# A change to a kernel

A Trainium2 kernel in Tile. Each change is traced through the code before it is run; then its result is given, and at the end why.

## The inputs

From the reference program:

~~~python
D_MODEL = 1024
BATCH = 1
SEQ = 512
DEPTH = 2
GRID_W = 64
N_MIXERS = 4
GROUP_WIDTH = D_MODEL // N_MIXERS
HEAD_DIM = 64
Q_BLOCK = 128
EPS = 1e-6
NA_HEADS = GROUP_WIDTH // HEAD_DIM
NA_WIN_ROWS = 8
NA_WIN_COLS = 16
DIFF_HEADS = GROUP_WIDTH // HEAD_DIM
DIFF_QK_DIM = HEAD_DIM // 2
DIFF_V_DIM = HEAD_DIM
GQA_HEADS = GROUP_WIDTH // HEAD_DIM
GQA_KV_HEADS = GQA_HEADS // 2
ROPE_THETA = 10000.0
MLA_HEADS = GROUP_WIDTH // HEAD_DIM
MLA_Q_LORA = GROUP_WIDTH
MLA_KV_LORA = GROUP_WIDTH // 2
MLA_NOPE_DIM = HEAD_DIM
MLA_ROPE_DIM = HEAD_DIM // 2
MLA_V_DIM = HEAD_DIM
D_FF = -(-8 * D_MODEL // (3 * 256)) * 256
IN_SIZES = (
    NA_HEADS * HEAD_DIM, NA_HEADS * HEAD_DIM, NA_HEADS * HEAD_DIM,
    DIFF_HEADS * 2 * DIFF_QK_DIM, DIFF_HEADS * 2 * DIFF_QK_DIM, DIFF_HEADS * DIFF_V_DIM,
    GQA_HEADS * HEAD_DIM, GQA_KV_HEADS * HEAD_DIM, GQA_KV_HEADS * HEAD_DIM,
    MLA_Q_LORA, MLA_KV_LORA, MLA_ROPE_DIM,
)
IN_WIDTH = sum(IN_SIZES)
def setup_inputs(seed: int = 0) -> dict:
    key = jax.random.key(seed)
    ks = jax.random.split(key, 21)
    def normal(k, shape, scale):
        return scale * jax.random.normal(k, shape, jnp.float32)
    def gain(k, shape):
        return 1.0 + normal(k, shape, 0.05)
    return {
        "x": normal(ks[0], (BATCH, SEQ, D_MODEL), 1.0),
        "pre_mix_norm": gain(ks[1], (DEPTH, D_MODEL)),
        "w_in": normal(ks[2], (DEPTH, D_MODEL, IN_WIDTH), D_MODEL ** -0.5),
        "na_rel_bias": normal(ks[3], (DEPTH, NA_HEADS, 2 * NA_WIN_ROWS - 1, 2 * NA_WIN_COLS - 1), 0.1),
        "diff_lambda_q1": normal(ks[4], (DEPTH, DIFF_QK_DIM), 0.1),
        "diff_lambda_k1": normal(ks[5], (DEPTH, DIFF_QK_DIM), 0.1),
        "diff_lambda_q2": normal(ks[6], (DEPTH, DIFF_QK_DIM), 0.1),
        "diff_lambda_k2": normal(ks[7], (DEPTH, DIFF_QK_DIM), 0.1),
        "diff_subln": gain(ks[8], (DEPTH, DIFF_V_DIM)),
        "gqa_q_norm": gain(ks[9], (DEPTH, HEAD_DIM)),
        "gqa_k_norm": gain(ks[10], (DEPTH, HEAD_DIM)),
        "mla_q_norm": gain(ks[11], (DEPTH, MLA_Q_LORA)),
        "mla_kv_norm": gain(ks[12], (DEPTH, MLA_KV_LORA)),
        "mla_w_uq": normal(ks[13], (DEPTH, MLA_Q_LORA, MLA_HEADS * (MLA_NOPE_DIM + MLA_ROPE_DIM)), MLA_Q_LORA ** -0.5),
        "mla_w_ukv": normal(ks[14], (DEPTH, MLA_KV_LORA, MLA_HEADS * (MLA_NOPE_DIM + MLA_V_DIM)), MLA_KV_LORA ** -0.5),
        "w_o": normal(ks[15], (DEPTH, MIX_WIDTH, D_MODEL), MIX_WIDTH ** -0.5),
        "post_mix_norm": gain(ks[16], (DEPTH, D_MODEL)),
        "pre_ffn_norm": gain(ks[17], (DEPTH, D_MODEL)),
        "ffn_w_gate_up": normal(ks[18], (DEPTH, D_MODEL, 2 * D_FF), D_MODEL ** -0.5),
        "ffn_w_down": normal(ks[19], (DEPTH, D_FF, D_MODEL), D_FF ** -0.5),
        "post_ffn_norm": gain(ks[20], (DEPTH, D_MODEL)),
    }
def setup_inputs(seed=0):
    import zlib
    import numpy as np
    out = dict(_drawn_inputs(seed))
    spreads = {}
    factors = {'na_rel_bias': 3.024,
     'diff_lambda_q2': 15.057,
     'gqa_q_norm': 8.0,
     'gqa_k_norm': 8.0,
     'mla_q_norm': 7.344,
     'mla_kv_norm': 4.343,
     'diff_lambda_q1': 2.822}
    for name, (base, spread) in spreads.items():
        noise = np.random.default_rng([zlib.crc32(name.encode()), seed]).standard_normal(out[name].shape)
        drawn = base * np.exp(spread * noise) if base else spread * noise
        out[name] = __import__('jax').numpy.asarray(drawn.astype(out[name].dtype))
    for name, factor in factors.items():
        out[name] = (out[name] * factor).astype(out[name].dtype)
    return out
~~~

## The kernel

This version passes the check below. Parts that the changes do not touch are left out, as marked.

~~~python
import math
from contextlib import ExitStack
import concourse.bass as bass
import concourse.tile as tile
from concourse import mybir
from concourse.masks import make_identity
from concourse._compat import with_exitstack
F32 = mybir.dt.float32
F32R = mybir.dt.float32r
AF = mybir.ActivationFunctionType
ALU = mybir.AluOpType
AX = mybir.AxisListType
P = 128
S = 512
D = 1024
DEPTH = 2
EPS = 1e-6
NT = S // P
ND = D // P
NF = 2816 // P
CH = 1024
ATTN_SCALE = 64 ** -0.5
DIFF_SCALE = 32 ** -0.5
MLA_SCALE = 96 ** -0.5
NA_K0 = (0, 64, 192, 256)
@with_exitstack
def encoder_kernel(
    ctx: ExitStack,
    tc: tile.TileContext,
    x, win_f, win_v, win_g, win_m, wuq, wukv, wo, wgu, wdn, nrm, natab, alibi,
    gqw, mlw, subw, lamv, cosg, sing, cosk, sink, cosq, sinq, out,
):
    nc = tc.nc
    V, A, G, PE, SP = nc.vector, nc.scalar, nc.gpsimd, nc.tensor, nc.sync
    const = ctx.enter_context(tc.tile_pool(name="const", bufs=1))
    wp = ctx.enter_context(tc.tile_pool(name="wp", bufs=1))
    gp = ctx.enter_context(tc.tile_pool(name="gp", bufs=1))
    sm = ctx.enter_context(tc.tile_pool(name="sm", bufs=1))
    ps = ctx.enter_context(tc.tile_pool(name="ps", bufs=1, space=bass.MemoryType.PSUM))
    PSB = {"mm": 3, "sc": 2, "tp": 2, "av": 1}
    def bank(tag):
        return ps.tile([P, 512], F32, name=f"ps_{tag}", tag=tag, bufs=PSB[tag])
    def small(n, tag, bufs=8):
        return sm.tile([P, n], F32, name=tag, tag=tag, bufs=bufs)
    ident = const.tile([P, P], F32, name="ident")
    make_identity(nc, ident)
    mhalf = const.tile([P, 8], F32, name="mhalf")
    V.memset(mhalf, -0.5)
    bones = const.tile([P, 2], F32, name="bones")
# ... lines 50 to 52 left out
    cosg_t = const.tile([P, NT, 64], F32, name="cosg_t")
    sing_t = const.tile([P, NT, 64], F32, name="sing_t")
    cosk_t = const.tile([P, NT, 32], F32, name="cosk_t")
    sink_t = const.tile([P, NT, 32], F32, name="sink_t")
    xs = gp.tile([P, NT, D], F32, name="xs")
    def load_norm(l, j, w):
        SP.dma_start(w, nrm[l, j])
        return w
    wcnt = [0]
    def load_w(src, n, lo_eng="v"):
        raw = wp.tile([P, CH], F32, name="raw", tag="raw", bufs=2)
        hi = wp.tile([P, CH], F32R, name="whi", tag="whi", bufs=4)
        lo = wp.tile([P, CH], F32R, name="wlo", tag="wlo", bufs=4)
        SP.dma_start(raw[:, :n], src)
        A.activation(hi[:, :n], raw[:, :n], AF.Copy)
        e = G if lo_eng == "g" else V
        e.tensor_tensor(lo[:, :n], raw[:, :n], hi[:, :n].bitcast(F32), ALU.subtract)
        return hi, lo
    def rstd_from(ss, n, inv):
        r = small(n, "rs")
        V.tensor_scalar(r, ss, inv, EPS, ALU.mult, ALU.add)
        o = small(n, "rstd")
        G.tensor_tensor(o, r, mhalf[:, :n], ALU.pow)
        return o
    def rstd_sum(ss):
        st = small(1, "sst")
        V.tensor_tensor(st, ss[:, 0:1], ss[:, 1:2], ALU.add)
        return rstd_from(st, 1, 1.0 / D)
    def split(dst_hi, dst_lo, src, scale=None):
        if scale is None:
            A.activation(dst_hi, src, AF.Copy)
            V.tensor_tensor(dst_lo, src, dst_hi.bitcast(F32), ALU.subtract)
        else:
            A.activation(dst_hi, src, AF.Copy if isinstance(scale, float) else AF.Identity, scale=scale)
            V.scalar_tensor_tensor(dst_lo, src, scale, dst_hi.bitcast(F32), ALU.mult, ALU.subtract)
    def mm3(o, lh, ll, rh, rl, start, stop):
        PE.matmul(o, lh, rh, start=start, stop=False)
        PE.matmul(o, ll, rh, start=False, stop=False)
        PE.matmul(o, lh, rl, start=False, stop=stop)
    def prenorm_tile(t, w, hT_h, hT_l, half):
        ss = small(2, "ss")
        for h in range(2):
            A.activation(half("jk"), xs[:, t, h * 512:(h + 1) * 512], AF.Square, accum_out=ss[:, h:h + 1])
        r = rstd_sum(ss)
        for g in range(2):
            sl = slice(g * 512, (g + 1) * 512)
            xn = half("xn")
            V.scalar_tensor_tensor(xn, xs[:, t, sl], r, w[:, sl], ALU.mult, ALU.mult)
            tp = bank("tp")
            for j in range(4):
                PE.transpose(tp[:, j * P:(j + 1) * P], xn[:, j * P:(j + 1) * P], ident)
            tv = tp.rearrange("p (j q) -> p j q", j=4)
            split(hT_h[:, 4 * g:4 * g + 4, t * P:(t + 1) * P],
                  hT_l[:, 4 * g:4 * g + 4, t * P:(t + 1) * P], tv)
    def postnorm_tile(t, halves, w, half):
        ss = small(2, "ss")
        for h in range(2):
            A.activation(half("jk"), halves[h], AF.Square, accum_out=ss[:, h:h + 1])
        r = rstd_sum(ss)
        for h in range(2):
            sl = slice(h * 512, (h + 1) * 512)
            u = half("u")
            V.scalar_tensor_tensor(u, halves[h], r, w[:, sl], ALU.mult, ALU.mult)
            V.tensor_tensor(xs[:, t, sl], xs[:, t, sl], u, ALU.add)
    def new_hT():
        h = gp.tile([P, ND, S], F32R, name="hT_h", tag="hT_h")
        lo = gp.tile([P, ND, S], F32R, name="hT_l", tag="hT_l")
        return h, lo
    def mixers(l, hT_h, hT_l, ap):
        done = set()
        def stk():
            return ap.tile([P, S], F32R, name="stk", tag="stk", bufs=18)
        def tmp():
            return ap.tile([P, S], F32, name="tmp", tag="tmp", bufs=2)
        def new_mix():
            return ap.tile([P, S], F32, name="mix", tag="mix", bufs=ND)
        def new_p():
            return ap.tile([P, S], F32, name="p", tag="p", bufs=6)
        def new_v(n):
            return ap.tile([P, NT, n, P], F32R, name="v", tag=f"v{n}", bufs=n // 2)
        def new_tab():
            return ap.tile([P, CH], F32, name="tab", tag="tab", bufs=2)
        def proj_feat(src):
            hi, lo = load_w(src, 1024, "g")
            o = bank("mm")
            for d in range(ND):
                sl = slice(d * P, (d + 1) * P)
                mm3(o, hi[:, sl], lo[:, sl], hT_h[:, d, :], hT_l[:, d, :], d == 0, d == ND - 1)
                if d % 2 == 1:
                    yield 1.3
            return o
        def load_tok(src, n, e="g"):
            return [load_w(src[c], 2 * n, e) for c in range(4)]
        def proj_tok(ws, n, t):
            o = bank("mm")
            for d in range(ND):
                hi, lo = ws[d // 2]
                sl = slice((d % 2) * n, (d % 2) * n + n)
                tt = slice(t * P, (t + 1) * P)
                mm3(o[:, :n], hT_h[:, d, tt], hT_l[:, d, tt], hi[:, sl], lo[:, sl], d == 0, d == ND - 1)
                if d % 2 == 1:
                    yield 1.3
            return o
        def hl(src, scale=None):
            h, lo = stk(), stk()
            split(h, lo, src, scale)
            return h, lo
        def cp(dst, src):
            SP.dma_start(dst.bitcast(F32), src.bitcast(F32))
        def put_v(vt, t, src):
            s_ = src.rearrange("p (h c) -> p h c", c=64)
            split(vt[:, t, :, 0:64], vt[:, t, :, 64:128], s_)
        def pair_q(o, scale):
            h, lo = hl(o, scale)
            qa, qb = stk(), stk()
            cp(qa[0:64, :], h[0:64, :])
            cp(qa[64:128, :], lo[0:64, :])
            cp(qb[0:64, :], h[64:128, :])
            cp(qb[64:128, :], lo[64:128, :])
            return qa, qb
        def pair_k(o):
            h, lo = hl(o)
            res = []
            for b in range(2):
                kh, kl = stk(), stk()
                for c in range(2):
                    cp(kh[c * 64:c * 64 + 64, :], h[b * 64:b * 64 + 64, :])
                    cp(kl[c * 64:c * 64 + 64, :], lo[b * 64:b * 64 + 64, :])
                res.append((kh, kl))
            return res
# ... lines 183 to 192 left out
        nlam = small(1, "nlam", 1)
        V.tensor_tensor(nlam, le[:, 1:2], le[:, 0:1], ALU.subtract)
        V.tensor_scalar(nlam, nlam, -lambda_init, None, ALU.add)
        sw = small(1, "sw", 1)
        SP.dma_start(sw, subw[l])
        V.tensor_scalar(sw, sw, 1.0 - lambda_init, None, ALU.mult)
        gw = ap.tile([P, P], F32, name="gw", tag="gw", bufs=1)
        SP.dma_start(gw, gqw[l])
        mw = small(3, "mw", 1)
        SP.dma_start(mw, mlw[l])
        vts = {}
        Q = {}
        K = {}
        def proj_stream():
            def diff_stacks(pr):
                def build(o, scale, lay, dma):
                    if dma:
                        hls = hl(o, scale)
                        res = [stk() for _ in range(4)]
                        for j in range(4):
                            for c in range(4):
                                cp(res[j][32 * c:32 * c + 32, :], hls[lay[c]][32 * j:32 * j + 32, :])
                        return res
                    res = [stk() for _ in range(4)]
                    blk = [[r_[32 * c:32 * c + 32, :] for c in range(4)] for r_ in res]
                    h1, l1 = lay.index(0), lay.index(1)
                    h2, l2 = 3 - lay[::-1].index(0), 3 - lay[::-1].index(1)
                    for j in range(4):
                        A.activation(blk[j][h1], o[32 * j:32 * j + 32, :], AF.Copy, scale=scale)
                        V.scalar_tensor_tensor(blk[j][l1], o[32 * j:32 * j + 32, :], scale, blk[j][h1].bitcast(F32),
                                               ALU.mult, ALU.subtract)
                    for j in range(4):
                        G.tensor_scalar(blk[j][h2], blk[j][h1].bitcast(F32), 1.0, 1.0, ALU.mult, ALU.mult)
                        if j % 2:
                            V.tensor_copy(blk[j][l2], blk[j][l1].bitcast(F32))
                        else:
                            A.activation(blk[j][l2], blk[j][l1].bitcast(F32), AF.Copy)
                    return res
                o = yield from proj_feat(win_f[l, 2 * pr])
                qs = build(o, DIFF_SCALE, (0, 0, 1, 1), pr > 0)
                o = yield from proj_feat(win_f[l, 2 * pr + 1])
                ks = build(o, 1.0, (0, 1, 0, 1), pr > 0)
                for hh in range(2):
                    Q["df", 2 * pr + hh] = qs[2 * hh:2 * hh + 2]
                    K["df", 2 * pr + hh] = ks[2 * hh:2 * hh + 2]
                done.add(f"df{pr}")
            ws = load_tok(win_v[l], 512, "v")
            vts["na"], vts["df"] = new_v(4), new_v(4)
            for t in range(NT):
                o = yield from proj_tok(ws, 512, t)
                put_v(vts["na"], t, o[:, 0:256])
                put_v(vts["df"], t, o[:, 256:512])
            done.add("v")
            yield from diff_stacks(0)
            yield from diff_stacks(1)
            if l == 0:
                SP.dma_start(cosk_t, cosk)
                SP.dma_start(sink_t, sink)
                SP.dma_start(cosg_t, cosg)
                SP.dma_start(sing_t, sing)
            ws = load_tok(win_m[l], 416)
            kr = tmp().rearrange("p (t c) -> p t c", t=NT)
            G.memset(kr[:, :, 0:64], 0.0)
            cn = [new_mix().rearrange("p (t c) -> p t c", t=NT) for _ in range(3)]
            for t in range(NT):
                o = yield from proj_tok(ws, 416, t)
                jk = tmp()
                ss = small(2, "mss")
                A.activation(jk[:, 0:256], o[:, 0:256], AF.Square, accum_out=ss[:, 0:1])
                A.activation(jk[:, 256:384], o[:, 256:384], AF.Square, accum_out=ss[:, 1:2])
                V.tensor_scalar(ss[:, 0:1], ss[:, 0:1], 0.5, None, ALU.mult)
                r = rstd_from(ss, 2, 1.0 / 128)
                for j in range(3):
                    V.tensor_scalar(cn[j][:, t, :], o[:, j * P:(j + 1) * P], r[:, j // 2:j // 2 + 1], None, ALU.mult)
                ks_ = small(32, "kst", 2)
                V.tensor_tensor(kr[:, t, 64:96], o[:, 384:416], cosk_t[:, t, :], ALU.mult)
                V.tensor_tensor(ks_[:, 0:16], o[:, 400:416], sink_t[:, t, 0:16], ALU.mult)
                V.tensor_tensor(ks_[:, 16:32], o[:, 384:400], sink_t[:, t, 16:32], ALU.mult)
                V.tensor_tensor(kr[:, t, 64:96], kr[:, t, 64:96], ks_, ALU.add)
            for pr in range(2):
                o = yield from proj_feat(win_f[l, 4 + 2 * pr])
                qs = pair_q(o, ATTN_SCALE)
                o = yield from proj_feat(win_f[l, 5 + 2 * pr])
                ks = pair_k(o)
                for hh in range(2):
                    Q["na", 2 * pr + hh] = qs[hh]
                    K["na", 2 * pr + hh] = ks[hh]
                done.add(f"na{pr}")
            cT = []
            for j in range(3):
                tp = bank("tp")
                for t in range(NT):
                    PE.transpose(tp[:, t * P:(t + 1) * P], cn[j][:, t, :], ident)
                h, lo = stk(), stk()
                split(h, lo, tp, mw[:, j:j + 1])
                cT.append((h, lo))
                yield 0.5
            tp = bank("tp")
            for t in range(NT):
                PE.transpose(tp[0:96, t * P:(t + 1) * P], kr[:, t, 0:96], ident)
            krs = new_mix().bitcast(F32R)
            split(krs[64:96, :], krs[96:128, :], tp[64:96, :])
            uh, ul = load_w(wuq[l], 1024, "g")
            kh_, kl_ = load_w(wukv[l], 512, "g")
            yield 0.5
            def proj_q(m):
                o = bank("mm")
                for j in range(2):
                    sl = slice((j * 4 + m) * P, (j * 4 + m + 1) * P)
                    mm3(o, uh[:, sl], ul[:, sl], cT[j][0], cT[j][1], j == 0, j == 1)
                return o
            co, si = tmp(), tmp()
            SP.dma_start(co, cosq)
            SP.dma_start(si, sinq)
            o1 = proj_q(2)
            o2 = proj_q(3)
            V.scalar_tensor_tensor(co, o1, MLA_SCALE, co, ALU.mult, ALU.mult)
            V.scalar_tensor_tensor(si, o2, MLA_SCALE, si, ALU.mult, ALU.mult)
            V.tensor_tensor(co, co, si, ALU.add)
            yield 2.6
            qr = (new_mix().bitcast(F32R), new_mix().bitcast(F32R))
            split(qr[0], qr[1], co)
            vts["ml"] = new_v(4)
            for t in range(NT):
                o = bank("mm")
                tt = slice(t * P, (t + 1) * P)
                mm3(o[:, :256], cT[2][0][:, tt], cT[2][1][:, tt], kh_[:, 256:512], kl_[:, 256:512], True, True)
                put_v(vts["ml"], t, o[:, 0:256])
                yield 0.35
            st = [[None] * 4 for _ in range(4)]
            def ml_q(pr):
                o = proj_q(pr)
                for h in (2 * pr, 2 * pr + 1):
                    st[h][0], st[h][1] = stk(), stk()
                    hf = 64 * (h % 2)
                    split(st[h][0][0:64, :], st[h][1][0:64, :], o[hf:hf + 64, :], MLA_SCALE)
                    for i in range(2):
                        cp(st[h][i][64:96, :], qr[i][32 * h:32 * h + 32, :])
                    Q["ml", h] = st[h][0:2]
            def ml_k(pr):
                o = bank("mm")
                sl = slice(pr * P, (pr + 1) * P)
                mm3(o, kh_[:, sl], kl_[:, sl], cT[2][0], cT[2][1], True, True)
                for h in (2 * pr, 2 * pr + 1):
                    st[h][2], st[h][3] = stk(), stk()
                    hf = 64 * (h % 2)
                    split(st[h][2][0:64, :], st[h][3][0:64, :], o[hf:hf + 64, :])
                    for i in range(2):
                        cp(st[h][2 + i][64:96, :], krs[64 + 32 * i:96 + 32 * i, :])
                    K["ml", h] = st[h][2:4]
                done.add(f"ml{pr}")
            for pr in range(2):
                ml_q(pr)
                yield 1.3
                ml_k(pr)
                yield 0.65
            while ("na", 3) not in done:
                yield None
            ws = load_tok(win_g[l], 512)
            vts["gq"] = new_v(2)
            qa_, qb_ = new_tab(), new_tab()
            qk = [v_.rearrange("p (t c) -> p t c", t=NT) for v_ in (qa_[:, 0:S], qa_[:, S:2 * S], qb_[:, 0:S])]
            for t in range(NT):
                o = yield from proj_tok(ws, 512, t)
                jk = tmp()
                A.activation(jk[:, 0:384], o[:, 0:384], AF.Square)
                ss = small(6, "gss")
                V.tensor_reduce(ss, jk[:, 0:384].rearrange("p (a b) -> p a b", a=6), AX.X, ALU.add)
                r = rstd_from(ss, 6, 1.0 / 64)
                nf = tmp()[:, 0:384]
                n = nf.rearrange("p (a b) -> p a b", a=6)
                V.tensor_tensor(n, o[:, 0:384].rearrange("p (a b) -> p a b", a=6),
                                r.rearrange("p (a b) -> p a b", b=1).broadcast_to([P, 6, 64]), ALU.mult)
                put_v(vts["gq"], t, o[:, 384:512])
                for a, b, c in ((0, 4, 0), (4, 6, 64)):
# ... lines 368 to 382 left out
            def tposed(j):
                tp = bank("tp")
                for t in range(NT):
                    PE.transpose(tp[:, t * P:(t + 1) * P], qk[j][:, t, :], ident)
                return tp
# ... lines 388 to 396 left out
        stream = proj_stream()
        def pump(us):
            while us > 0:
                c = next(stream, None)
                if c is None:
                    return
                us -= c
        def need(key):
            while key not in done:
                next(stream)
        def softmax_raw(o, bias, dst):
# ... lines 408 to 411 left out
            else:
                n = bias.shape[-1]
                src, sgn = ap.tile([P, S], F32, name="s", tag="s", bufs=2)[:, :n], -1.0
# ... lines 415 to 421 left out
        def soft_step(hd, qt):
            kind, i = hd["key"]
            q, k = Q[hd["key"]], K[hd["key"]]
            tt = slice(qt * P, (qt + 1) * P)
            p1 = new_p()
            hd["p"].append(p1)
            if kind == "df":
                p2 = ap.tile([P, S], F32, name="p2", tag="p2", bufs=1)
                rs = []
                for s_, p in ((0, p1), (1, p2)):
                    o = bank("sc")
                    PE.matmul(o, q[s_][:, tt], k[s_], start=True, stop=True)
                    rs.append(softmax_raw(o, hd["tab"][:, 384 - P * qt:896 - P * qt], p))
                G.tensor_scalar(p2, p2, rs[1], nlam, ALU.mult, ALU.mult)
                V.scalar_tensor_tensor(p1, p1, rs[0], p2, ALU.mult, ALU.add)
                return
            o = bank("sc")
            b = None
            k0, n = (NA_K0[qt], 256) if kind == "na" else (0, S)
            o, pd = o[:, :n], p1[:, k0:k0 + n]
            if kind == "ml":
                mm3(o, q[0][0:96, tt], q[1][0:96, tt], k[0][0:96, :], k[1][0:96, :], True, True)
            else:
                PE.matmul(o, q[:, tt], k[0][:, k0:k0 + n], start=True, stop=False)
                PE.matmul(o, q[:, tt], k[1][:, k0:k0 + n], start=False, stop=True)
            if kind == "na":
                b = hd["tab"][:, qt * 256:qt * 256 + 256]
                lo, hi = (qt // 2) * P, (qt // 2) * P + 384
                for a0, a1 in ((lo, k0), (k0 + n, hi)):
                    if a1 > a0:
                        G.memset(p1[:, a0:a1], 0.0)
            r = softmax_raw(o, b, pd)
            G.tensor_scalar(pd, pd, r, 1.0, ALU.mult, ALU.mult)
        def key_tiles(u):
            hd, qp, kp = u
            if hd["key"][0] == "na":
                return [qp, qp + 1] if kp == 0 else [qp + 2]
            return [2 * kp, 2 * kp + 1]
        def tp_step(u):
            hd, qp, kp = u
            tp = bank("tp")
            kts = key_tiles(u)
            for k, kt in enumerate(kts):
                for q in range(2):
                    c = (2 * k + q) * P
                    PE.transpose(tp[:, c:c + P], hd["p"][2 * qp + q][:, kt * P:(kt + 1) * P], ident)
            ph = ap.tile([P, S], F32R, name="pTh", tag="pTh", bufs=2)
            pl = ap.tile([P, S], F32R, name="pTl", tag="pTl", bufs=2)
            n = len(kts) * 256
            split(ph[:, :n], pl[:, :n], tp[:, :n])
            hd["pT"][qp, kp] = (ph, pl)
        def av_step(u):
            hd, qp, kp = u
            if qp == 0 and kp == 0:
                hd["av"] = bank("av")
            kind, i = hd["key"]
            vt = vts[kind]
            j = i // 2 if kind == "gq" else i
            o = hd["av"][:, qp * 256:qp * 256 + 256]
            kts = key_tiles(u)
            for k, kt in enumerate(kts):
                for w, pt in enumerate(hd["pT"][qp, kp]):
                    PE.matmul(o, vt[:, kt, j, :], pt[:, k * 256:k * 256 + 256],
                              start=(kp == 0 and k == 0 and w == 0), stop=(kp == 1 and k == len(kts) - 1 and w == 1))
            if qp == 1 and kp == 1:
                fin_step(hd)
        def fin_step(hd):
            up = ap.tile([64, S], F32, name="avu", tag="avu", bufs=1)
            A.activation(up, hd["av"][64:128, :], AF.Copy)
            hf = hd["half"] * 64
            V.tensor_tensor(mix[hd["e"]][hf:hf + 64, :], hd["av"][0:64, :], up, ALU.add)
            if hd["key"][0] == "df" and hd["half"] == 1:
                later.append([1, subln(mix[hd["e"]])])
        def subln(m):
            sq = tmp()
            A.activation(sq, m, AF.Square)
            yield
            o = bank("tp")
            for qt in range(NT):
                PE.matmul(o[:, 2 * qt:2 * qt + 2], sq[:, qt * P:(qt + 1) * P], bones, start=True, stop=True)
            r = rstd_from(o[:, 0:8], 8, 1.0 / 64)
            rv = tmp()
            V.tensor_copy(rv.rearrange("p (a d) -> p a d", a=8),
                          r.rearrange("p (a b) -> p a b", b=1).broadcast_to([P, 8, 64]))
            yield
            yield
            o2 = bank("tp")
            for qt in range(NT):
                PE.transpose(o2[:, qt * P:(qt + 1) * P], rv[:, qt * P:(qt + 1) * P], ident)
            V.scalar_tensor_tensor(m, m, sw, o2, ALU.mult, ALU.mult)
        later = []
        units = []
        rates = {"df": 2.0, "na": 1.6, "ml": 1.3, "gq": 0}
        for kind, e0 in (("df", 2), ("na", 0), ("ml", 6), ("gq", 4)):
            for i in range(4):
                hd = dict(key=(kind, i), e=e0 + i // 2, half=i % 2, p=[], pT={})
                units += [(hd, u // 2, u % 2) for u in range(4)]
        mix = [None] * ND
        LAG = 4
        for n in range(len(units) + LAG + 1):
            if n < len(units):
                hd, a, b = units[n]
                kind, i = hd["key"]
                if a == 0 and b == 0:
                    done.add(hd["key"])
                    need(f"{kind}{i // 2}")
                    if hd["half"] == 0:
                        mix[hd["e"]] = new_mix()
                    if kind in ("df", "na"):
                        hd["tab"] = new_tab()
                        if kind == "df":
                            SP.dma_start(hd["tab"][:, :896], alibi[i])
                        else:
                            SP.dma_start(hd["tab"], natab[l, i])
                soft_step(hd, 2 * a + b)
            for g in list(later):
                if next(g[1], 0) == 0:
                    later.remove(g)
            if LAG <= n < len(units) + LAG:
                tp_step(units[n - LAG])
            if n > LAG:
                av_step(units[n - LAG - 1])
            if n < len(units):
                pump(rates[kind])
        for g in later:
            for _ in g[1]:
                pass
        def half(kind):
            tag, n = {"jk": ("s", 2), "u": ("tmp", 2), "xn": ("pTh", 2)}[kind]
            return ap.tile([P, S], F32, name=kind, tag=tag, bufs=n)
        return mix, stk, half, new_p, new_tab
    E_ORDER = [2, 3, 0, 1, 6, 7, 4, 5]
    def out_proj(l, mix, stk, half, new_p, new_tab):
        w1 = load_norm(l, 1, new_tab())
        w2 = load_norm(l, 2, new_tab())
        mh, ml = {}, {}
        for e in E_ORDER:
            mh[e], ml[e] = stk(), stk()
            A.activation(mh[e], mix[e], AF.Copy)
            G.tensor_tensor(ml[e], mix[e], mh[e].bitcast(F32), ALU.subtract)
        hT = new_hT()
        y0 = [new_p() for _ in range(NT)]
        for h in range(2):
            ws = [load_w(wo[l, h, c], 1024) for c in range(4)]
            for t in range(NT):
                o = bank("mm")
                tt = slice(t * P, (t + 1) * P)
                for i, e in enumerate(E_ORDER):
                    hi, lo = ws[i // 2]
                    sl = slice((i % 2) * 512, (i % 2) * 512 + 512)
                    mm3(o, mh[e][:, tt], ml[e][:, tt], hi[:, sl], lo[:, sl], i == 0, i == ND - 1)
                if h == 0:
                    A.activation(y0[t], o, AF.Copy)
                else:
                    postnorm_tile(t, [y0[t], o], w1, half)
                    prenorm_tile(t, w2, hT[0], hT[1], half)
        return hT
    def ffn(l, fp, hT):
        hT_h, hT_l = hT
        ah = fp.tile([P, NF, S], F32R, name="ah", tag="ah", bufs=1)
        al = fp.tile([P, NF, S], F32R, name="al", tag="al", bufs=1)
        def half(kind):
            tag, n = {"jk": ("jk", 1), "u": ("sg", 3), "xn": ("xn", 2)}[kind]
            return fp.tile([P, S], F32, name=kind, tag=tag, bufs=n)
        def gu_mm(o, wt, c0, c1):
            hi, lo = wt
            for d in range(ND):
                sl = slice(d * P, (d + 1) * P)
                mm3(o[:, c0:c1], hi[:, sl], lo[:, sl], hT_h[:, d, c0:c1], hT_l[:, d, c0:c1], d == 0, d == ND - 1)
        first = []
        for f in range(2):
            for j, tag in ((0, "mm"), (1, "sc")):
                wt = load_w(wgu[l, f, j], 1024)
                o = bank(tag)
                gu_mm(o, wt, 0, 256)
                first.append((o, wt))
        for o, wt in first:
            gu_mm(o, wt, 256, 512)
        for f in range(NF):
            if f < 2:
                o2 = [first[2 * f][0], first[2 * f + 1][0]]
            else:
                o2 = []
                for j, tag in ((0, "mm"), (1, "sc")):
                    wt = load_w(wgu[l, f, j], 1024)
                    o = bank(tag)
                    gu_mm(o, wt, 0, S)
                    o2.append(o)
            sg = half("u")
            A.activation(sg, o2[0], AF.Silu)
            V.tensor_tensor(sg, sg, o2[1], ALU.mult)
            A.activation(ah[:, f, :], sg, AF.Copy)
            G.tensor_tensor(al[:, f, :], sg, ah[:, f, :].bitcast(F32), ALU.subtract)
        w1 = load_norm(l, 3, fp.tile([P, D], F32, name="nw", tag="nw", bufs=2))
        last = l == DEPTH - 1
        hT = None
        if not last:
            w2 = load_norm(l + 1, 0, fp.tile([P, D], F32, name="nw", tag="nw", bufs=2))
            hT = new_hT()
        acc = [[bank("tp"), bank("tp")], [bank("av"), bank("mm")], [bank("sc"), bank("sc")], [bank("mm"), bank("mm")]]
        LAST = 4
        def dn(f, t, wt, hs=(0, 1)):
            hi, lo = wt
            tt = slice(t * P, (t + 1) * P)
            for h in hs:
                sl = slice(h * 512, (h + 1) * 512)
                mm3(acc[t][h], ah[:, f, tt], al[:, f, tt], hi[:, sl], lo[:, sl], f == 0, f == NF - 1)
        for f in range(NF - LAST):
            wt = load_w(wdn[l, f], 1024)
            for t in range(NT):
                dn(f, t, wt)
        wts = [load_w(wdn[l, f], 1024) for f in range(NF - LAST, NF)]
        for t in range(NT):
            for h in range(2):
                for i in range(LAST):
                    dn(NF - LAST + i, t, wts[i], (h,))
            postnorm_tile(t, acc[t], w1, half)
            if last:
                SP.dma_start(out[t * P:(t + 1) * P, :], xs[:, t, :])
            else:
                prenorm_tile(t, w2, hT[0], hT[1], half)
        return hT
    with tc.tile_pool(name="pn", bufs=1) as pn:
        SP.dma_start(xs[:, 0, :], x[:, 0, :])
        w = load_norm(0, 0, pn.tile([P, D], F32, name="nw", tag="nw", bufs=1))
        for t in range(1, NT):
            SP.dma_start(xs[:, t, :], x[:, t, :])
        hT = new_hT()
        for t in range(NT):
            prenorm_tile(t, w, hT[0], hT[1], lambda k: pn.tile([P, S], F32, name="pnt", tag="pnt" + k, bufs=2 if k == "jk" else 4))
    for l in range(DEPTH):
        with tc.tile_pool(name=f"ap{l}", bufs=1) as ap:
            hT = out_proj(l, *mixers(l, hT[0], hT[1], ap))
        with tc.tile_pool(name=f"fp{l}", bufs=1) as fp:
            hT = ffn(l, fp, hT)
_INS = ["x", "win_f", "win_v", "win_g", "win_m", "wuq", "wukv", "wo", "wgu", "wdn", "nrm", "natab", "alibi",
        "gqw", "mlw", "subw", "lamv", "cosg", "sing", "cosk", "sink", "cosq", "sinq"]
_OUTS = [((512, 1024), "float32")]
def _rope_tables(pos, d):
    import numpy as np
    inv = (np.float32(10000.0) ** (-np.arange(0, d, 2, dtype=np.float32) / np.float32(d))).astype(np.float32)
    ang = pos.astype(np.float32)[:, None] * inv[None, :]
    c, s = np.cos(ang), np.sin(ang)
    return np.concatenate([c, c], 1), np.concatenate([-s, s], 1)
def _layout(inp):
# ... lines 667 to 669 left out
    xc = a["x"].reshape(8, 64, D).transpose(1, 0, 2).reshape(S, D)
    r["x"] = xc.reshape(NT, P, D).transpose(1, 0, 2)
    wi = a["w_in"].reshape(DEPTH, ND, P, 2464)
    def feat(c0):
        return wi[:, :, :, c0:c0 + P].transpose(0, 2, 1, 3).reshape(DEPTH, P, ND * P)
    def tok(cols):
        w = wi[:, :, :, cols]
        n = w.shape[-1]
        return w.reshape(DEPTH, 4, 2, P, n).transpose(0, 1, 3, 2, 4).reshape(DEPTH, 4, P, 2 * n)
# ... lines 679 to 688 left out
    order = [2, 3, 0, 1, 6, 7, 4, 5]
# ... lines 690 to 708 left out
    pr = np.arange(P)[:, None]
# ... lines 710 to 715 left out
    r["subw"] = np.tile(a["diff_subln"], (1, 2))[:, :, None]
# ... lines 717 to 720 left out
    cc, sc = _rope_tables(pos % 64, 32)
# ... lines 722 to 726 left out
    r["cosq"], r["sinq"] = np.tile(cp_.T, (4, 1)), np.tile(sp_.T, (4, 1))
    return r
def kernel(**inputs):
# ... lines 730 to 737 left out
    for name in _INS:
        a = _np.ascontiguousarray(laid[name], dtype=_np.float32)
        arrays[f"in_{name}_dram"] = a
        args.append(nc.dram_tensor(f"in_{name}_dram", a.shape, _mybir.dt.from_np(a.dtype), kind="ExternalInput").ap())
    for i, (shape, dtype) in enumerate(_OUTS):
        dt = _mybir.dt.from_np(_np.dtype(dtype))
        args.append(nc.dram_tensor(f"out_{i}_dram", shape, dt, kind="ExternalOutput").ap())
# ... lines 745 to 749 left out
~~~

## The check

Each version is built for the chip and then run in the instruction-level simulator with its race detector on. The run must end, and the outputs must be finite and agree with the reference within bounds. A version can fail by a data race, a semaphore race, a deadlock, NaN or inf, wrong values, a read of memory that it has not written, or a refusal by the build. The simulator fills memory that was never written with NaN and refuses most reads of bytes that still belong to an earlier tile. Tile gives a tile its slot at its first write; tiles of one tag take their slots in the order in which the code first writes them, while other ready work may be reordered; a deadlock over slots is found when the kernel is built.

## Change 1, to the kernel above

~~~diff
--- before.py
+++ after.py
@@ -23,6 +23,21 @@
 DIFF_SCALE = 32 ** -0.5
 MLA_SCALE = 96 ** -0.5
 NA_K0 = (0, 64, 192, 256)
+class PinnedTensor:
+    def __init__(self, tc):
+        self.tc, self.prev = tc, None
+    def _pin(self, ins):
+        if self.prev is not None:
+            self.tc.add_manual_dep(
+                ins.ins, self.prev,
+                mybir.DependencyInfo(mybir.DependencyClass.NoSync, mybir.DependencyReason.DATA),
+                reason="tensor engine order",
+            )
+        self.prev = ins.ins.name
+    def matmul(self, *a, **k):
+        self._pin(self.tc.nc.tensor.matmul(*a, **k))
+    def transpose(self, *a, **k):
+        self._pin(self.tc.nc.tensor.transpose(*a, **k))
 @with_exitstack
 def encoder_kernel(
     ctx: ExitStack,
@@ -31,7 +46,8 @@
     gqw, mlw, subw, lamv, cosg, sing, cosk, sink, cosq, sinq, out,
 ):
     nc = tc.nc
-    V, A, G, PE, SP = nc.vector, nc.scalar, nc.gpsimd, nc.tensor, nc.sync
+    V, A, G, SP = nc.vector, nc.scalar, nc.gpsimd, nc.sync
+    PE = PinnedTensor(tc)
     const = ctx.enter_context(tc.tile_pool(name="const", bufs=1))
     wp = ctx.enter_context(tc.tile_pool(name="wp", bufs=1))
     gp = ctx.enter_context(tc.tile_pool(name="gp", bufs=1))
@@ -94,16 +110,20 @@
         for h in range(2):
             A.activation(half("jk"), xs[:, t, h * 512:(h + 1) * 512], AF.Square, accum_out=ss[:, h:h + 1])
         r = rstd_sum(ss)
+        xns = []
         for g in range(2):
             sl = slice(g * 512, (g + 1) * 512)
-            xn = half("xn")
-            V.scalar_tensor_tensor(xn, xs[:, t, sl], r, w[:, sl], ALU.mult, ALU.mult)
-            tp = bank("tp")
-            for j in range(4):
-                PE.transpose(tp[:, j * P:(j + 1) * P], xn[:, j * P:(j + 1) * P], ident)
-            tv = tp.rearrange("p (j q) -> p j q", j=4)
-            split(hT_h[:, 4 * g:4 * g + 4, t * P:(t + 1) * P],
-                  hT_l[:, 4 * g:4 * g + 4, t * P:(t + 1) * P], tv)
+            xns.append(half("xn"))
+            V.scalar_tensor_tensor(xns[g], xs[:, t, sl], r, w[:, sl], ALU.mult, ALU.mult)
+        def turn():
+            for g in range(2):
+                tp = bank("tp")
+                for j in range(4):
+                    PE.transpose(tp[:, j * P:(j + 1) * P], xns[g][:, j * P:(j + 1) * P], ident)
+                tv = tp.rearrange("p (j q) -> p j q", j=4)
+                split(hT_h[:, 4 * g:4 * g + 4, t * P:(t + 1) * P],
+                      hT_l[:, 4 * g:4 * g + 4, t * P:(t + 1) * P], tv)
+        return turn
     def postnorm_tile(t, halves, w, half):
         ss = small(2, "ss")
         for h in range(2):
@@ -118,7 +138,7 @@
         h = gp.tile([P, ND, S], F32R, name="hT_h", tag="hT_h")
         lo = gp.tile([P, ND, S], F32R, name="hT_l", tag="hT_l")
         return h, lo
-    def mixers(l, hT_h, hT_l, ap):
+    def mixers(l, hT_h, hT_l, turns, ap):
         done = set()
         def stk():
             return ap.tile([P, S], F32R, name="stk", tag="stk", bufs=18)
@@ -203,6 +223,9 @@
         vts = {}
         Q = {}
         K = {}
+        def gate(key):
+            while key not in done:
+                yield None
         def proj_stream():
             def diff_stacks(pr):
                 def build(o, scale, lay, dma):
@@ -240,11 +263,23 @@
             vts["na"], vts["df"] = new_v(4), new_v(4)
             for t in range(NT):
                 o = yield from proj_tok(ws, 512, t)
+                if turns:
+                    turns.pop(0)()
                 put_v(vts["na"], t, o[:, 0:256])
                 put_v(vts["df"], t, o[:, 256:512])
             done.add("v")
             yield from diff_stacks(0)
             yield from diff_stacks(1)
+            def na_stacks(pr):
+                o = yield from proj_feat(win_f[l, 4 + 2 * pr])
+                qs = pair_q(o, ATTN_SCALE)
+                o = yield from proj_feat(win_f[l, 5 + 2 * pr])
+                ks = pair_k(o)
+                for hh in range(2):
+                    Q["na", 2 * pr + hh] = qs[hh]
+                    K["na", 2 * pr + hh] = ks[hh]
+                done.add(f"na{pr}")
+            yield from na_stacks(0)
             if l == 0:
                 SP.dma_start(cosk_t, cosk)
                 SP.dma_start(sink_t, sink)
@@ -269,15 +304,7 @@
                 V.tensor_tensor(ks_[:, 0:16], o[:, 400:416], sink_t[:, t, 0:16], ALU.mult)
                 V.tensor_tensor(ks_[:, 16:32], o[:, 384:400], sink_t[:, t, 16:32], ALU.mult)
                 V.tensor_tensor(kr[:, t, 64:96], kr[:, t, 64:96], ks_, ALU.add)
-            for pr in range(2):
-                o = yield from proj_feat(win_f[l, 4 + 2 * pr])
-                qs = pair_q(o, ATTN_SCALE)
-                o = yield from proj_feat(win_f[l, 5 + 2 * pr])
-                ks = pair_k(o)
-                for hh in range(2):
-                    Q["na", 2 * pr + hh] = qs[hh]
-                    K["na", 2 * pr + hh] = ks[hh]
-                done.add(f"na{pr}")
+            yield from na_stacks(1)
             cT = []
             for j in range(3):
                 tp = bank("tp")
@@ -312,6 +339,7 @@
             yield 2.6
             qr = (new_mix().bitcast(F32R), new_mix().bitcast(F32R))
             split(qr[0], qr[1], co)
+            yield from gate(("na", 2))
             vts["ml"] = new_v(4)
             for t in range(NT):
                 o = bank("mm")
@@ -341,13 +369,17 @@
                         cp(st[h][2 + i][64:96, :], krs[64 + 32 * i:96 + 32 * i, :])
                     K["ml", h] = st[h][2:4]
                 done.add(f"ml{pr}")
-            for pr in range(2):
-                ml_q(pr)
-                yield 1.3
-                ml_k(pr)
-                yield 0.65
-            while ("na", 3) not in done:
-                yield None
+            yield from gate(("na", 2))
+            ml_q(0)
+            yield 1.3
+            yield from gate(("na", 3))
+            ml_k(0)
+            yield 0.65
+            yield from gate(("ml", 0))
+            ml_q(1)
+            yield 1.3
+            ml_k(1)
+            yield 0.65
             ws = load_tok(win_g[l], 512)
             vts["gq"] = new_v(2)
             qa_, qb_ = new_tab(), new_tab()
@@ -490,9 +522,13 @@
             A.activation(up, hd["av"][64:128, :], AF.Copy)
             hf = hd["half"] * 64
             V.tensor_tensor(mix[hd["e"]][hf:hf + 64, :], hd["av"][0:64, :], up, ALU.add)
-            if hd["key"][0] == "df" and hd["half"] == 1:
-                later.append([1, subln(mix[hd["e"]])])
-        def subln(m):
+            if hd["half"] == 1:
+                if hd["key"][0] == "df":
+                    later.append(subln(hd["e"]))
+                else:
+                    final.add(hd["e"])
+        def subln(e):
+            m = mix[e]
             sq = tmp()
             A.activation(sq, m, AF.Square)
             yield
@@ -509,9 +545,64 @@
             for qt in range(NT):
                 PE.transpose(o2[:, qt * P:(qt + 1) * P], rv[:, qt * P:(qt + 1) * P], ident)
             V.scalar_tensor_tensor(m, m, sw, o2, ALU.mult, ALU.mult)
+            final.add(e)
+        def half(kind):
+            tag, n = {"jk": ("s", 2), "u": ("tmp", 2), "xn": ("p", 6)}[kind]
+            return ap.tile([P, S], F32, name=kind, tag=tag, bufs=n)
+        def out_stream():
+            w1 = load_norm(l, 1, new_tab())
+            w2 = load_norm(l, 2, new_tab())
+            mh, ml = {}, {}
+            def mm_e(o, ws, t, i):
+                e = E_ORDER[i]
+                tt = slice(t * P, (t + 1) * P)
+                hi, lo = ws[i // 2]
+                sl = slice((i % 2) * 512, (i % 2) * 512 + 512)
+                mm3(o, mh[e][:, tt], ml[e][:, tt], hi[:, sl], lo[:, sl], i == 0, i == ND - 1)
+            ws = [load_w(wo[l, 0, c], 1024) for c in range(4)]
+            banks = [bank("mm") for _ in range(3)]
+            for i, e in enumerate(E_ORDER):
+                if i == 5:
+                    yield from gate(("gq", 2))
+                while e not in final:
+                    yield None
+                mh[e], ml[e] = stk(), stk()
+                A.activation(mh[e], mix[e], AF.Copy)
+                G.tensor_tensor(ml[e], mix[e], mh[e].bitcast(F32), ALU.subtract)
+                if i == ND - 1:
+                    break
+                for t in range(3):
+                    mm_e(banks[t], ws, t, i)
+                    yield 0.64
+                if i == ND - 2:
+                    while "soft" not in done:
+                        yield None
+                    banks.append(bank("sc"))
+                    for k in range(ND - 1):
+                        mm_e(banks[3], ws, 3, k)
+                        yield 0.64
+            y0 = []
+            for t in range(NT):
+                mm_e(banks[t], ws, t, ND - 1)
+                y0.append(new_p())
+                A.activation(y0[t], banks[t], AF.Copy)
+            ws = [load_w(wo[l, 1, c], 1024) for c in range(4)]
+            hT = new_hT()
+            turns = []
+            for t in range(NT):
+                o = bank("mm")
+                for i in range(ND):
+                    mm_e(o, ws, t, i)
+                if t >= 2:
+                    turns.pop(0)()
+                postnorm_tile(t, [y0[t], o], w1, half)
+                turns.append(prenorm_tile(t, w2, hT[0], hT[1], half))
+            res.append((hT, turns))
+        res = []
+        final = set()
         later = []
         units = []
-        rates = {"df": 2.0, "na": 1.6, "ml": 1.3, "gq": 0}
+        rates = {"df": 2.4, "na": 1.4, "ml": 1.4, "gq": 0.84}
         for kind, e0 in (("df", 2), ("na", 0), ("ml", 6), ("gq", 4)):
             for i in range(4):
                 hd = dict(key=(kind, i), e=e0 + i // 2, half=i % 2, p=[], pT={})
@@ -525,6 +616,10 @@
                 if a == 0 and b == 0:
                     done.add(hd["key"])
                     need(f"{kind}{i // 2}")
+                    if (kind, i) == ("gq", 0):
+                        while next(stream, None) is not None:
+                            pass
+                        stream = out_stream()
                     if hd["half"] == 0:
                         mix[hd["e"]] = new_mix()
                     if kind in ("df", "na"):
@@ -533,50 +628,27 @@
                             SP.dma_start(hd["tab"][:, :896], alibi[i])
                         else:
                             SP.dma_start(hd["tab"], natab[l, i])
+                    if n == 0:
+                        pump(5.0)
                 soft_step(hd, 2 * a + b)
+                rate = rates[kind]
+                pump(rate / 2)
+            else:
+                done.add("soft")
+                rate = 2.0
             for g in list(later):
-                if next(g[1], 0) == 0:
+                if next(g, 0) == 0:
                     later.remove(g)
             if LAG <= n < len(units) + LAG:
                 tp_step(units[n - LAG])
+            pump(rate / 2)
             if n > LAG:
                 av_step(units[n - LAG - 1])
-            if n < len(units):
-                pump(rates[kind])
-        for g in later:
-            for _ in g[1]:
-                pass
-        def half(kind):
-            tag, n = {"jk": ("s", 2), "u": ("tmp", 2), "xn": ("pTh", 2)}[kind]
-            return ap.tile([P, S], F32, name=kind, tag=tag, bufs=n)
-        return mix, stk, half, new_p, new_tab
+        for _ in stream:
+            pass
+        return res[0]
     E_ORDER = [2, 3, 0, 1, 6, 7, 4, 5]
-    def out_proj(l, mix, stk, half, new_p, new_tab):
-        w1 = load_norm(l, 1, new_tab())
-        w2 = load_norm(l, 2, new_tab())
-        mh, ml = {}, {}
-        for e in E_ORDER:
-            mh[e], ml[e] = stk(), stk()
-            A.activation(mh[e], mix[e], AF.Copy)
-            G.tensor_tensor(ml[e], mix[e], mh[e].bitcast(F32), ALU.subtract)
-        hT = new_hT()
-        y0 = [new_p() for _ in range(NT)]
-        for h in range(2):
-            ws = [load_w(wo[l, h, c], 1024) for c in range(4)]
-            for t in range(NT):
-                o = bank("mm")
-                tt = slice(t * P, (t + 1) * P)
-                for i, e in enumerate(E_ORDER):
-                    hi, lo = ws[i // 2]
-                    sl = slice((i % 2) * 512, (i % 2) * 512 + 512)
-                    mm3(o, mh[e][:, tt], ml[e][:, tt], hi[:, sl], lo[:, sl], i == 0, i == ND - 1)
-                if h == 0:
-                    A.activation(y0[t], o, AF.Copy)
-                else:
-                    postnorm_tile(t, [y0[t], o], w1, half)
-                    prenorm_tile(t, w2, hT[0], hT[1], half)
-        return hT
-    def ffn(l, fp, hT):
+    def ffn(l, fp, hT, turns):
         hT_h, hT_l = hT
         ah = fp.tile([P, NF, S], F32R, name="ah", tag="ah", bufs=1)
         al = fp.tile([P, NF, S], F32R, name="al", tag="al", bufs=1)
@@ -595,6 +667,7 @@
                 o = bank(tag)
                 gu_mm(o, wt, 0, 256)
                 first.append((o, wt))
+            turns.pop(0)()
         for o, wt in first:
             gu_mm(o, wt, 256, 512)
         for f in range(NF):
@@ -635,25 +708,32 @@
             for h in range(2):
                 for i in range(LAST):
                     dn(NF - LAST + i, t, wts[i], (h,))
+            if turns and t >= 2:
+                turns.pop(0)()
             postnorm_tile(t, acc[t], w1, half)
             if last:
                 SP.dma_start(out[t * P:(t + 1) * P, :], xs[:, t, :])
             else:
-                prenorm_tile(t, w2, hT[0], hT[1], half)
-        return hT
+                turns.append(prenorm_tile(t, w2, hT[0], hT[1], half))
+        return hT, turns
     with tc.tile_pool(name="pn", bufs=1) as pn:
         SP.dma_start(xs[:, 0, :], x[:, 0, :])
         w = load_norm(0, 0, pn.tile([P, D], F32, name="nw", tag="nw", bufs=1))
         for t in range(1, NT):
             SP.dma_start(xs[:, t, :], x[:, t, :])
         hT = new_hT()
+        turns = []
         for t in range(NT):
-            prenorm_tile(t, w, hT[0], hT[1], lambda k: pn.tile([P, S], F32, name="pnt", tag="pnt" + k, bufs=2 if k == "jk" else 4))
+            tn = prenorm_tile(t, w, hT[0], hT[1], lambda k: pn.tile([P, S], F32, name="pnt", tag="pnt" + k, bufs=2 if k == "jk" else 8))
+            if t < 2:
+                tn()
+            else:
+                turns.append(tn)
     for l in range(DEPTH):
         with tc.tile_pool(name=f"ap{l}", bufs=1) as ap:
-            hT = out_proj(l, *mixers(l, hT[0], hT[1], ap))
+            hT, turns = mixers(l, hT[0], hT[1], turns, ap)
         with tc.tile_pool(name=f"fp{l}", bufs=1) as fp:
-            hT = ffn(l, fp, hT)
+            hT, turns = ffn(l, fp, hT, turns)
 _INS = ["x", "win_f", "win_v", "win_g", "win_m", "wuq", "wukv", "wo", "wgu", "wdn", "nrm", "natab", "alibi",
         "gqw", "mlw", "subw", "lamv", "cosg", "sing", "cosk", "sink", "cosq", "sinq"]
 _OUTS = [((512, 1024), "float32")]
~~~

### Trace

1. The diff, in order.
 - `PinnedTensor`: every matmul and transpose gets a NoSync edge to the previous one.
 - `prenorm_tile`: xn writes now; transposes, `tp` banks and hT splits in a returned `turn`.
 - `mixers`: takes `turns`, adds `gate`; two turns run inside the `win_v` loop; `na_stacks(0)` moves before `win_m`; gates before the ml V tile, `ml_q(0)`, `ml_k(0)` and `ml_q(1)` (tags `stk` 18, `v4` 2, `mix` 8).
 - `subln`/`final`; `half("xn")` moves from `pTh` to `p` (6).
 - `out_stream` replaces `out_proj`: three `mm` banks plus one `sc`, run during gq.
 - Rates change, with two pumps per unit.
 - `ffn`: two turns after the first half-width matmuls, later ones deferred; `pn` xn bufs 4 to 8.

2. Pin direction. `add_manual_dep(ins.ins, self.prev, ...)` names the new instruction first and the older one second, so edges point backward and form a chain without a cycle. The tensor stream is thus code order, and any slot wait that code order cannot satisfy would now deadlock. Slots therefore have to be counted.

3. Stream pacing. `need("df0")` ends at df1's first yield. `pump(5.0)` takes four yields of 1.3. In df, `pump(1.2)` takes one yield, so two per unit.
 - n=1: df1 finishes and na0 q starts.
 - n=3, second pump: `pair_q`.
 - n=5, second pump: `pair_k`, then `win_m`.
 - n=13, second pump: na1 q. n=17: `pair_k` of na1.

4. Does the early na0 exhaust `stk`? df0 holds 8. df1 reaches 8+4+2+4=18, then 16. At n=3 the pair_q hl makes 18. qa and qb need df head 0 released; its last score matmul is in n=3's `soft_step`, ahead of that pump. Then 12+2+2(hl)+4=20 for `pair_k`, so the last two wait for df head 1 at n=7. Those writers are DMAs; hl has already read the `mm` bank. The only tensor work between n=5 and n=7 is `win_m` t=0, scores, transposes and AV, none needing na0 stacks. No cycle.

5. cT at n=17 and 18: na0 6, na1 6, cT 6: exactly 18 once the hl temporaries are copied. No tensor instruction later in the chain is needed for that. `gate(("na", 2))` stops the stream until n=24. There `ml_q(0)` sees 6+6+4=16; `ml_k(0)` at n=28 sees 3+6+4+4=17. At n=32, `gate(("ml", 0))` opens: 6+8+4=18, cT 0 and 1 go free, and `ml_k(1)` makes 18 again. Each count closes on heads whose scores come earlier in code.

6. `v4` has two slots for na, df, ml. The ml V write is at n=24; df's last AV is n=20. Closed by the gate line.

7. `tmp` has two. kr holds one from n=5 to the transposes at n=18. In n=13, subln's sq is written before t=3's jk, so jk waits for the sum matmul at n=14. Between these the chain holds one tp_step, an AV step, scores and na1 projection pieces using other `mm` banks; none needs jk. rv follows jk and is released at n=17; co and si come at n=18. The second subln starts at n=21, after co is split. `mix` stays within 8, because cn is released at n=18 and krs and the qr pair go before mix 4 and 5 are written.

8. `out_stream` starts at n=48 after the projection stream is drained, so its four `whi` slots and three `mm` banks have no rival; scores use `sc`, the rest `tp` and `av`. The gq stack build is partly left out; `soft_step` uses one q per head and two k per kv head, which gives 8 live. With i=0..4: 8+10=18. i=5 waits on `gate(("gq", 2))`, which frees 4: 4+14=18. The last pair waits for `final`, after all scores. `sc` is taken only after `"soft"`. `e` is final for 2, 3, 0, 1 before n=48; 6 at n=44; 7 at n=52; 4 at n=60; 5 at n=68, then `for _ in stream` drains. `tab` is free for w1 and w2 once the gq tables are transposed.
 Each bank has one accumulation group open, started at i==0; interleaving across banks does not let one group's `first_mm` clear another's bits, since the Trainium skill's PSUM page bounds the zero region by one bank.

9. `p` in the tail: y0 takes 4, t=0's xn makes 6. t=1's pair takes y0[0] and y0[1], already read by their postnorms. t=2 follows turn 0 and t=3 follows turn 1, so slots exist. The order of first writes has no reversal.

10. FFN start: `gu_mm(o, wt, 0, 256)` reads hT columns of tiles 0 and 1, turned at t=2 and t=3 of `out_stream`. The two pops turn tiles 2 and 3 before `gu_mm(o, wt, 256, 512)`. All hT columns have a writer first.

11. FFN tail, tag `xn` with only 2 bufs. Tile 1's pair needs tile 0's transposes, called at t=2 after `dn` for tile 2. Those matmuls need no xn, and tile 0's `tp` accumulators are freed by postnorm(0). Vector work need not stay in code order, so turn 0's splits may pass the waiting xn write. Tile 2's pair waits on turn 1 at t=3 likewise. Tile 3's pair waits on turn 2, called in the next layer after `proj_tok` t=0, which needs only tile 0 columns. Turn 3 follows `proj_tok` t=1, and t=2 and t=3 projections come after. Late, but no cycle.

12. Pools: turns read `pn`, `p` and fp `xn` tiles after the `with` block ends. Is that memory handed on too soon? A tile's release depends on all its accessors and scheduling happens at context exit, so later transposes count. Could the new pool then block the old? Before the turns, the tensor chain uses `wp`, `gp` and `ps` only; `put_v` is after the pop, and ffn's `sg` after both pops. The only printed new-pool write earlier is gw's DMA, read by no projection. Three `mm` banks carry t=0 and t=1 even if put_v is held. So the handover can wait without closing a loop. How the builder treats access after the block is not shown; this is the remaining risk.

13. Names: `E_ORDER` is bound before `mixers` is called; `stream` is rebound in the scope that `pump` reads; `res[0]` is filled by the drain; in the last layer `turns` is empty and guarded by `if turns`. `pn` grows to about 24 KiB, far below `ap`.

14. Weighing: no certain fault found. The riskiest access is the deferred transposes of xn past the pool's end, closed by release after all accessors and by the tensor chain needing no new-pool tile before the turns. The forecast is a pass, with slot deadlock or a refused late read as the residual.

Verdict before the run: it passes the check (chance of passing: 73 in 100).

### Result

The version passed the check.

## Why change 1 passed

A near version deadlocked:

~~~text
DeadlockException: Deadlock detected!
Tile sw_6174 (needed by I-6175, InstDMACopy from kernel.py::217) is waiting for a slot of tag 'sw' (without tag= or offset=, a tile's tag is its name) of pool 'sm' (bufs=1); all of that tag's slots are held by sw_201.
Tile whi_2158 (needed by I-2161, InstActivation from kernel.py::83) is waiting for a slot of tag 'whi' (without tag= or offset=, a tile's tag is its name) of pool 'wp' (bufs=4); all of that tag's slots are held by whi_1619, whi_1625, whi_2146, whi_2152.
[cut]
~~~

From that version to this one:

~~~diff
--- before.py
+++ after.py
@@ -340,4 +340,5 @@
             qr = (new_mix().bitcast(F32R), new_mix().bitcast(F32R))
             split(qr[0], qr[1], co)
+            yield from gate(("na", 2))
             vts["ml"] = new_v(4)
             for t in range(NT):
~~~

The tightest place is tag `v4`: `bufs=n // 2` gives two slots for the na, df and ml tables. The ml table's first write needs the df table released after its last AV matmul, in the loop trip n=20. `PinnedTensor` keeps tensor work in code order, so anything ahead of that matmul must not need the slot. `yield from gate(("na", 2))` holds the ml V loop back until n=24.

Without that line, `pump` reaches the loop at n=19. Its four tiles all come before n=19's `av_step`. `put_v` cannot write, tiles 0 to 2 keep the three `mm` banks, and tile 3's matmul, which needs a fourth, stands in the chain ahead of the df matmuls.

The printed message names only `whi` and `sw`; the rest is cut. Both fit as consequences: likely whi_1619 and whi_1625 are `uh` and `kh_`, still needed by the blocked ml work, with whi_2158 a later `win_g` load. Likely sw_6174 is layer 1's, and sw_201 waits for the second `subln`.

The deciding rule, that a slot's release must not lie later in the pinned chain than tensor work that depends on the slot, comes from the code and Tile's slot allocation. The kernel before change 1 had neither gate nor pin on that loop.

On a chip. No chip run of this version is shown, and a pass in the simulator leaves that open.

The trace in hindsight. The forecast was right. Step 6 decided it: `v4` has two slots, df's last AV is at n=20, the ml write at n=24, closed by the gate. It did not work out what happens without the gate, at n=19. Two trip numbers are false. Step 5 puts `ml_q(0)` at n=24; the ml V loop takes both pumps of that trip, so `ml_q(0)` comes at n=25, with the same count of 16. The other is step 7's "released at n=17"; `subln` started at n=13 runs its transposes at its fourth call, n=16. The conclusion stands, since `co` and `si` come at n=18. The result settles step 12's doubt about tiles used after their pool's block. Step 8's gq stack count and step 12's list of early pool writes rested partly on left-out lines.

To carry over. When tensor instructions are pinned to code order and a generator's work is moved earlier, check for each slot or bank it needs that the releasing matmul is already earlier in that order, or that no tensor instruction ahead of that matmul depends on the slot or bank.
